# A change to a kernel

A Trainium2 kernel in Tile for eight cores. Each change is traced through the code before it is run; then its result is given, and at the end why.

## The inputs

From the reference program:

~~~python
D_MODEL = 2048
BATCH = 1
SEQ = 512
DEPTH = 1
CHUNK = 64
HEAD_DIM = 128
N_HEADS_SB = 8
N_HEADS_FOX = 8
W_SB = N_HEADS_SB * HEAD_DIM
W_FOX = N_HEADS_FOX * HEAD_DIM
MIX_WIDTH = W_SB + W_FOX
IN_COLS = 3 * W_SB + 3 * W_FOX + N_HEADS_FOX
D_FF = 4 * D_MODEL
Q_BLOCK = 128
EPS = 1e-6
kernel_name = "hybrid_stickbreaking_fox_block"
_drawn_inputs = setup_float32
def setup_float32(seed: int = 0) -> dict:
    key = jax.random.key(0)
    ks = jax.random.split(key, 12)
    f32 = jnp.float32
    x = jax.random.normal(ks[0], (BATCH, SEQ, D_MODEL), f32)
    g_attn = 1.0 + 0.05 * jax.random.normal(ks[1], (DEPTH, D_MODEL), f32)
    w_in = jax.random.normal(ks[2], (DEPTH, D_MODEL, IN_COLS), f32) * D_MODEL ** -0.5
    b_f = jax.random.uniform(ks[3], (DEPTH, N_HEADS_FOX), f32, 1.0, 4.0)
    g_out_sb = 1.0 + 0.05 * jax.random.normal(ks[4], (DEPTH, W_SB), f32)
    g_out_fox = 1.0 + 0.05 * jax.random.normal(ks[5], (DEPTH, W_FOX), f32)
    w_out = jax.random.normal(ks[6], (DEPTH, MIX_WIDTH, D_MODEL), f32) * MIX_WIDTH ** -0.5
    g_mlp = 1.0 + 0.05 * jax.random.normal(ks[7], (DEPTH, D_MODEL), f32)
    w_up = jax.random.normal(ks[8], (DEPTH, D_MODEL, D_FF), f32) * D_MODEL ** -0.5
    w_down = jax.random.normal(ks[9], (DEPTH, D_FF, D_MODEL), f32) * D_FF ** -0.5
    g_final = 1.0 + 0.05 * jax.random.normal(ks[10], (D_MODEL,), f32)
    return {"x": x, "g_attn": g_attn, "w_in": w_in, "b_f": b_f,
            "g_out_sb": g_out_sb, "g_out_fox": g_out_fox, "w_out": w_out,
            "g_mlp": g_mlp, "w_up": w_up, "w_down": w_down, "g_final": g_final}
def setup_float32(seed=0):
    import zlib
    import numpy as np
    out = dict(_drawn_inputs(seed))
    spreads = {}
    factors = {}
    for name, (base, spread) in spreads.items():
        noise = np.random.default_rng([zlib.crc32(name.encode()), seed]).standard_normal(out[name].shape)
        drawn = base * np.exp(spread * noise) if base else spread * noise
        out[name] = __import__('jax').numpy.asarray(drawn.astype(out[name].dtype))
    for name, factor in factors.items():
        out[name] = (out[name] * factor).astype(out[name].dtype)
    return out
def setup_inputs():
    return {k: jnp.asarray(v).astype(jnp.bfloat16) for k, v in setup_float32(0).items()}
~~~

## The kernel

This version passes the check below.

~~~python
import numpy as np
from concourse import mybir, bass
BF = mybir.dt.bfloat16
F32 = mybir.dt.float32
ACT = mybir.ActivationFunctionType
OP = mybir.AluOpType
AX = mybir.AxisListType
EPS = 1e-6
SCALE = 128 ** -0.5
BIG = -1.0e30
def input_shard_spec():
    a = ("core_a", "core_b", "hbm")
    return {"w_up": (None, None, a), "w_down": (None, a, None)}
def kernel(tc, ins, outs):
    nc = tc.nc
    x, w_in, w_out = ins["x"], ins["w_in"], ins["w_out"]
    w_up, w_down = ins["w_up"], ins["w_down"]
    out = outs[0]
    G8 = [list(range(8))]
    sp_pid = nc.sync.partition_id()
    tab = np.zeros((128, 16), np.float32)
    for p in range(128):
        tab[p, p % 16] = 1.0
    tab_d = nc.inline_tensor(tab)
    from contextlib import ExitStack
    es = ExitStack()
    with es:
        cp = es.enter_context(tc.sbuf_pool(name="cp", bufs=1))
        wp = es.enter_context(tc.sbuf_pool(name="wp", bufs=1))
        rp = es.enter_context(tc.sbuf_pool(name="rp", bufs=1))
        sp = es.enter_context(tc.sbuf_pool(name="sp", bufs=2))
        pp = es.enter_context(tc.psum_pool(name="pp", bufs=1))
        def ps(shape, dt=F32):
            return pp.tile(shape, dt, tag="mm", name="mm", bufs=2)
        def pz(shape, dt=F32):
            return pp.tile(shape, dt, tag="pz", name="pz", bufs=4)
        def pt_(shape, dt=F32):
            return pp.tile(shape, dt, tag="pt", name="pt", bufs=2)
        nc.scalar.preload_act_table_set("natural_log_exp_and_others")
        es.enter_context(tc.manual_schedule(engines={mybir.EngineType.PE,mybir.EngineType.DVE,mybir.EngineType.Activation}))
        early = tc.sbuf_pool(name="early", bufs=1)
        ep = early.__enter__()
        xt = []
        for i in range(4):
            xt.append(ep.tile([128, 2048], BF, name=f"x{i}"))
        def load_x(i):
            nc.sync.dma_start(out=xt[i][:], in_=x[0, i * 128:(i + 1) * 128, :])
        def load_w(dst, col, n=128):
            nc.sync.dma_start(
                out=dst,
                in_=w_in[0, :, bass.ds(sp_pid * n + col, n)].rearrange("(k p) c -> p k c", p=128))
        wq_s = ep.tile([128, 16, 128], BF, name="wq_s")
        wk_s = ep.tile([128, 16, 128], BF, name="wk_s")
        wq_f = ep.tile([128, 16, 128], BF, name="wq_f")
        wk_f = ep.tile([128, 16, 128], BF, name="wk_f")
        wvf = ep.tile([128, 16, 129], BF, name="wvf")
        wvs = ep.tile([128, 16, 128], BF, name="wvs")
        load_x(0)
        grow = cp.tile([50, 128], BF, name="grow")
        nc.sync.dma_start(out=grow[0:16, :], in_=ins["g_attn"][0].rearrange("(k p) -> k p", p=128))
        load_x(1)
        load_w(wq_f[:], 3072)
        load_x(2)
        load_x(3)
        load_w(wk_f[:], 4096)
        nc.sync.dma_start(out=grow[16:32, :], in_=ins["g_mlp"][0].rearrange("(k p) -> k p", p=128))
        nc.sync.dma_start(out=grow[32:33, :], in_=ins["g_out_sb"][0:1, bass.ds(sp_pid * 128, 128)])
        nc.sync.dma_start(out=grow[33:34, :], in_=ins["g_out_fox"][0:1, bass.ds(sp_pid * 128, 128)])
        nc.sync.dma_start(out=grow[34:50, :], in_=ins["g_final"][:].rearrange("(k p) -> k p", p=128))
        bfr = cp.tile([128, 1], BF, name="bfr")
        nc.sync.dma_start(out=bfr[:], in_=ins["b_f"][0, bass.ds(sp_pid, 1)].partition_broadcast(128))
        load_w(wvf[:, :, 0:128], 5120)
        load_w(wvf[:, :, 128:129], 6144, 1)
        load_w(wq_s[:], 0)
        load_w(wk_s[:], 1024)
        load_w(wvs[:], 2048)
        tabs = cp.tile([128, 16], F32, name="tabs")
        nc.sync.dma_start(out=tabs[:], in_=tab_d[:])
        wo = wp.tile([128, 2, 2048], BF, name="wo")
        nc.sync.dma_start(out=wo[:, 0, :], in_=w_out[0, bass.ds(sp_pid * 128, 128), :])
        nc.sync.dma_start(out=wo[:, 1, :], in_=w_out[0, bass.ds(sp_pid * 128 + 1024, 128), :])
        xr = cp.tile([64, 2048], BF, name="xr")
        for b in range(4):
            nc.sync.dma_start(out=xr[b * 16:(b + 1) * 16, :], in_=x[0, bass.ds(sp_pid * 16 + b * 128, 16), :])
        wu = []
        for c in range(4):
            t = wp.tile([128, 16, 256], BF, name=f"wu{c}")
            nc.sync.dma_start(out=t[:], in_=w_up[0, :, c * 256:(c + 1) * 256].rearrange("(k p) c -> p k c", p=128))
            wu.append(t)
        wz = cp.tile([128, 512], BF, name="wz")
        nc.vector.memset(wz[:], 0.0)
        g = nc.gpsimd
        ones = cp.tile([128, 128], BF, name="ones")
        g.memset(ones[:], 1.0)
        ident = cp.tile([128, 128], BF, name="ident")
        g.affine_select(out=ident[:], in_=ones[:], pattern=[[-1, 128]], compare_op=OP.is_equal,
                        fill=0.0, base=0, channel_multiplier=1)
        onesf = cp.tile([128, 128], F32, name="onesf")
        g.memset(onesf[:], 1.0)
        identf = cp.tile([128, 128], F32, name="identf")
        g.affine_select(out=identf[:], in_=onesf[:], pattern=[[-1, 128]], compare_op=OP.is_equal,
                        fill=0.0, base=0, channel_multiplier=1)
        epsb = cp.tile([128, 1], F32, name="epsb")
        g.memset(epsb[:], EPS)
        zer = cp.tile([128, 512], BF, name="zer")
        g.memset(zer[:], 0.0)
        nones = cp.tile([128, 128], BF, name="nones")
        g.memset(nones[:], -1.0)
        ntx = cp.tile([128, 128], BF, name="ntx")
        g.affine_select(out=ntx[:], in_=nones[:], pattern=[[1, 128]], compare_op=OP.is_ge,
                        fill=0.0, base=0, channel_multiplier=-1)
        mq = cp.tile([128, 128], BF, name="mq")
        g.affine_select(out=mq[:], in_=zer[:, 0:128], pattern=[[-1, 128]], compare_op=OP.is_ge,
                        fill=BIG, base=0, channel_multiplier=1)
        negm = cp.tile([128, 2, 256], BF, name="negm")
        g.affine_select(out=negm[:], in_=zer[:].rearrange("p (a b) -> p a b", a=2), pattern=[[-128, 2], [1, 256]],
                        compare_op=OP.is_gt, fill=BIG, base=0, channel_multiplier=-1)
        ntri = cp.tile([128, 128], BF, name="ntri")
        g.affine_select(out=ntri[:], in_=nones[:], pattern=[[-1, 128]], compare_op=OP.is_ge,
                        fill=0.0, base=0, channel_multiplier=1)
        bf32 = cp.tile([128, 1], F32, name="bf32")
        g.tensor_copy(bf32[:], bfr[:])
        esel = cp.tile([128, 16], BF, name="esel")
        g.tensor_copy(esel[:], tabs[:])
        def warm(n, w=512):
            if n:
                p = pt_([128, 512])
                for _ in range(n):
                    nc.tensor.matmul(p[:, 0:w], lhsT=wz[:, 0:128], rhs=wz[:, 0:w], start=True, stop=True)
        warm(7)
        gT = cp.tile([128, 16], F32, name="gT")
        gp = pt_([128, 64], BF)
        nc.tensor.transpose(gp[:, 0:16], grow[0:16, :], ident[0:16, 0:16])
        nc.vector.tensor_copy(gT[:], gp[:, 0:16])
        hT = [ep.tile([128, 16, 256], BF, name=f"hT{h}") for h in range(2)]
        def rstd_of(ss, n):
            lnv = sp.tile([128, 1], F32, tag="lnv", name="lnv", bufs=4)
            nc.scalar.activation(lnv[:], ss, ACT.Ln, bias=epsb[:], scale=1.0 / n)
            r = sp.tile([128, 1], F32, tag="rstd", name="rstd", bufs=4)
            nc.scalar.activation(r[:], lnv[:], ACT.Exp, scale=-0.5)
            return r
        rr = [None] * 4
        rb = cp.tile([128, 512], F32, name="rb")
        rbs = cp.tile([128, 512], F32, name="rbs")
        dgt = [None] * 4
        def norm_block(i):
            h, b = i // 2, i % 2
            for kq in range(2):
                tp = pz([128, 8, 128], BF)
                for k in range(8):
                    kk = kq * 8 + k
                    nc.tensor.transpose(tp[:, k, :], xt[i][:, kk * 128:(kk + 1) * 128], ident[:])
                if i == 1 and kq == 1:
                    for k in range(8):
                        nc.scalar.activation(hT[h][:, 8 + k, 128:256], tp[:, k, :], ACT.Copy, scale=gT[:, 8 + k:9 + k])
                else:
                    nc.vector.tensor_tensor(
                        out=hT[h][:, kq * 8:(kq + 1) * 8, b * 128:(b + 1) * 128], in0=tp[:],
                        in1=gT[:, kq * 8:(kq + 1) * 8].unsqueeze(2).to_broadcast([128, 8, 128]), op=OP.mult)
                yield
        def norm_sq(i):
            junk = sp.tile([128, 2048], BF, tag="part", name="part", bufs=2)
            ss = sp.tile([128, 1], F32, tag="ss", name="ss", bufs=4)
            nc.scalar.activation(junk[:], xt[i][:], ACT.Square, accum_out=ss[:])
            lnv = sp.tile([128, 1], F32, tag="lnv", name="lnv", bufs=4)
            nc.scalar.activation(lnv[:], ss[:], ACT.Ln, bias=epsb[:], scale=1.0 / 2048)
            r = cp.tile([128, 1], F32, name=f"rr{i}")
            nc.scalar.activation(r[:], lnv[:], ACT.Exp, scale=-0.5)
            rr[i] = r
        def norm_diag(i):
            dgt[i] = sp.tile([128, 128], F32, tag="dg", name="dg")
            nc.vector.tensor_scalar(out=dgt[i][:], in0=identf[:], scalar1=rr[i][:], scalar2=None, op0=OP.mult)
        def norm_bcast(h):
            p = pt_([128, 2, 128])
            for b in range(2):
                nc.tensor.matmul(p[:, b, :], lhsT=onesf[:], rhs=dgt[2 * h + b][:], start=(b == 0), stop=True,
                                 skip_group_check=True)
            w = slice(h * 256, (h + 1) * 256)
            nc.vector.tensor_copy(rb[:, w], p[:].rearrange("p a b -> p (a b)"))
            nc.vector.tensor_scalar(out=rbs[:, w], in0=rb[:, w], scalar1=SCALE, scalar2=None, op0=OP.mult)
        gT2 = cp.tile([128, 34], F32, name="gT2")
        def gains2():
            gp2 = pt_([128, 64], BF)
            nc.tensor.transpose(gp2[:, 0:50], grow[:, :], ident[0:50, 0:50])
            nc.vector.tensor_copy(gT2[:], gp2[:, 16:50])
        qs = cp.tile([128, 512], BF, name="qs")
        ks = cp.tile([128, 512], BF, name="ks")
        qf = cp.tile([128, 512], BF, name="qf")
        kf = cp.tile([128, 512], BF, name="kf")
        vs = [cp.tile([128, 128], BF, name=f"vs{i}") for i in range(4)]
        vf = [cp.tile([128, 128], BF, name=f"vf{i}") for i in range(4)]
        fl = [cp.tile([128, 2], F32, name=f"fl{h}") for h in range(2)]
        def qkv_t(dst, w, h, sc, pre=None):
            p = ps([128, 256])
            for k in range(16):
                nc.tensor.matmul(p[:], lhsT=w[:, k, :], rhs=hT[h][:, k, :], start=(k == 0), stop=(k == 15))
            if pre is not None:
                pre()
            nc.vector.tensor_tensor(out=dst[:, h * 256:(h + 1) * 256], in0=p[:],
                                    in1=(rbs if sc else rb)[:, h * 256:(h + 1) * 256], op=OP.mult)
        def qkv_v(i, fox_side):
            h, b = i // 2, i % 2
            n = 129 if fox_side else 128
            w = wvf if fox_side else wvs
            p = ps([128, n])
            for k in range(16):
                nc.tensor.matmul(p[:], lhsT=hT[h][:, k, b * 128:(b + 1) * 128], rhs=w[:, k, :],
                                 start=(k == 0), stop=(k == 15))
            if fox_side:
                nc.vector.tensor_scalar(out=fl[h][:, b:b + 1], in0=p[:, 128:129], scalar1=rr[i][:], scalar2=bf32[:],
                                        op0=OP.mult, op1=OP.add)
                nc.scalar.activation(vf[i][:], p[:, 0:128], ACT.Copy, scale=rr[i][:])
            else:
                nc.vector.tensor_scalar(out=vs[i][:], in0=p[:], scalar1=rr[i][:], scalar2=None, op0=OP.mult)
        lfs = []
        dgh = cp.tile([128, 4, 128], BF, name="dgh")
        dgl = cp.tile([128, 4, 128], BF, name="dgl")
        def gates(h):
            ab = sp.tile([128, 2], F32, tag="g_ab", name="g_ab")
            nc.scalar.activation(ab[:], fl[h][:], ACT.Abs)
            e = sp.tile([128, 2], F32, tag="g_e", name="g_e")
            nc.scalar.activation(e[:], ab[:], ACT.Exp, scale=-1.0)
            l = sp.tile([128, 2], F32, tag="g_l", name="g_l")
            nc.scalar.activation(l[:], e[:], ACT.Ln, bias=1.0)
            yield
            lf = sp.tile([128, 2], F32, tag="g_lf", name="g_lf")
            nc.vector.scalar_tensor_tensor(out=lf[:], in0=fl[h][:], scalar=0.0, in1=l[:], op0=OP.min, op1=OP.subtract)
            hib = cp.tile([128, 2], BF, name=f"lfh{h}")
            nc.vector.tensor_copy(hib[:], lf[:])
            lob = cp.tile([128, 2], BF, name=f"lfl{h}")
            nc.vector.tensor_tensor(out=lob[:], in0=lf[:], in1=hib[:], op=OP.subtract)
            lfs.append((hib, lob))
            yield
            cps = pt_([128, 2])
            for b in range(2):
                i = 2 * h + b
                for j in range(i + 1):
                    for t in range(2):
                        nc.tensor.matmul(cps[:, b:b + 1], lhsT=(ntx if j == i else nones)[:],
                                         rhs=lfs[j // 2][t][:, j % 2:j % 2 + 1], start=(b == 0 and j == 0 and t == 0),
                                         stop=True, skip_group_check=True)
            cs = sp.tile([128, 2], F32, tag="g_c", name="g_c")
            nc.vector.tensor_copy(cs[:], cps[:])
            chi = sp.tile([128, 2], BF, tag="g_chi", name="g_chi")
            nc.vector.tensor_copy(chi[:], cs[:])
            clo = sp.tile([128, 2], F32, tag="g_clo", name="g_clo")
            nc.vector.tensor_tensor(out=clo[:], in0=cs[:], in1=chi[:], op=OP.subtract)
            for b in range(2):
                i = 2 * h + b
                nc.vector.tensor_scalar(out=dgh[:, i, :], in0=ident[:], scalar1=cs[:, b:b + 1], scalar2=None, op0=OP.mult)
                nc.vector.tensor_scalar(out=dgl[:, i, :], in0=ident[:], scalar1=clo[:, b:b + 1], scalar2=None, op0=OP.mult)
        mixT = cp.tile([128, 4, 2, 128], BF, name="mixT")
        def head_out(h, head, o, rs):
            ss = sp.tile([128, 2], F32, tag="hss", name="hss", bufs=3)
            for b in range(2):
                junk = sp.tile([128, 128], BF, tag="hj", name="hj")
                nc.scalar.activation(junk[:], o[:, b, :], ACT.Square, accum_out=ss[:, b:b + 1],
                                     **({} if rs is None else {"scale": rs[:, b:b + 1]}))
            lnv = sp.tile([128, 2], F32, tag="hln", name="hln", bufs=3)
            nc.scalar.activation(lnv[:], ss[:], ACT.Ln, bias=epsb[:], scale=1.0 / 128)
            r = sp.tile([128, 2], F32, tag="hr", name="hr", bufs=3)
            nc.scalar.activation(r[:], lnv[:], ACT.Exp, scale=-0.5)
            yield
            on = sp.tile([128, 2, 128], BF, tag="on", name="on", bufs=3)
            for b in range(2):
                if rs is None:
                    nc.vector.tensor_scalar(out=on[:, b, :], in0=o[:, b, :], scalar1=r[:, b:b + 1], scalar2=None,
                                            op0=OP.mult)
                else:
                    nc.vector.tensor_scalar(out=on[:, b, :], in0=o[:, b, :], scalar1=r[:, b:b + 1],
                                            scalar2=rs[:, b:b + 1], op0=OP.mult, op1=OP.mult)
            yield
            tp = pt_([128, 2, 128], BF)
            for b in range(2):
                nc.tensor.transpose(tp[:, b, :], on[:, b, :], ident[:])
            nc.vector.tensor_scalar(out=mixT[:, 2 * h:2 * h + 2, head, :], in0=tp[:],
                                    scalar1=gT2[:, 16 + head:17 + head], scalar2=None, op0=OP.mult)
        def sb(h):
            n2 = h + 1
            q = qs[:, h * 256:(h + 1) * 256]
            zp, hi, lo, abt = {}, {}, {}, {}
            for jp in reversed(range(n2)):
                z = pz([128, 2, 256])
                for jj in range(2):
                    j = 2 * jp + jj
                    nc.tensor.matmul(z[:, jj, :], lhsT=ks[:, j * 128:(j + 1) * 128], rhs=q, start=(jj == 0), stop=True,
                                     skip_group_check=True)
                if jp == h:
                    nc.tensor.matmul(z[:], lhsT=ident[:], rhs=negm[:], start=False, stop=True, skip_group_check=True)
                zp[jp] = z
            def chain(jp):
                ab = sp.tile([128, 2, 256], F32, tag="ab", name="ab")
                nc.scalar.activation(ab[:], zp[jp][:], ACT.Abs)
                nc.scalar.activation(ab[:], ab[:], ACT.Exp, scale=-1.0)
                nc.scalar.activation(ab[:], ab[:], ACT.Ln, bias=1.0)
                abt[jp] = ab
            def split(jp):
                s = sp.tile([128, 2, 256], F32, tag="spl", name="spl")
                nc.vector.scalar_tensor_tensor(out=s[:], in0=zp[jp][:], scalar=0.0, in1=abt[jp][:], op0=OP.max, op1=OP.add)
                th = sp.tile([128, 2, 256], BF, tag="sphi", name="sphi", bufs=3)
                nc.vector.tensor_copy(th[:], s[:])
                tl = sp.tile([128, 2, 256], BF, tag="splo", name="splo", bufs=3)
                nc.vector.tensor_tensor(out=tl[:], in0=s[:], in1=th[:], op=OP.subtract)
                hi[jp] = th
                lo[jp] = tl
            chain(h)
            yield
            if h:
                chain(0)
            yield
            split(h)
            yield
            if h:
                split(0)
            yield
            aT = {}
            for jp in reversed(range(n2)):
                z = zp[jp]
                for jj in range(2):
                    j = 2 * jp + jj
                    seq = [(jq, t) for jq in range(j, 2 * n2) for t in ((hi, lo) if jq == j else (hi,))]
                    for jq, t in seq:
                        nc.tensor.matmul(z[:, jj, :], lhsT=(ntri[:] if jq == j else nones[:]),
                                         rhs=t[jq // 2][:, jq % 2, :], start=False, stop=True,
                                         skip_group_check=True)
                a = sp.tile([128, 2, 256], BF, tag="aT", name="aT", bufs=3)
                nc.scalar.activation(a[:], z[:], ACT.Exp)
                aT[jp] = a
                if jp:
                    yield
            yield
            o = pt_([128, 2, 128])
            for b in range(2):
                i = 2 * h + b
                for j in range(i + 1):
                    nc.tensor.matmul(o[:, b, :], lhsT=aT[j // 2][:, j % 2, b * 128:(b + 1) * 128], rhs=vs[j][:],
                                     start=(b == 0 and j == 0), stop=True, skip_group_check=True)
            yield from head_out(h, 0, o, None)
        def fox(h):
            nm = sp.tile([128, 2], F32, tag="nm", name="nm")
            p = sp.tile([128, 2, 512], BF, tag="pf", name="pf")
            s = sp.tile([128, 2], F32, tag="psm", name="psm")
            zs = []
            z = None
            for b in range(2):
                i = 2 * h + b
                nk = (i + 1) * 128
                if b == 0 or h:
                    z = pz([128, 512])
                    off = 0
                else:
                    off = 128
                first = off == 0
                zz = z[:, off:off + nk]
                nc.tensor.matmul(zz, lhsT=qf[:, i * 128:(i + 1) * 128], rhs=kf[:, 0:nk], start=first, stop=True,
                                 skip_group_check=True)
                for d in (dgh, dgl):
                    nc.tensor.matmul(zz, lhsT=ones[:], rhs=d[:, 0:i + 1, :], start=False, stop=True,
                                     skip_group_check=True)
                nc.tensor.matmul(zz[:, i * 128:nk], lhsT=ident[:], rhs=mq[:], start=False, stop=True,
                                 skip_group_check=True)
                zs.append(zz)
            for b in range(2):
                nc.vector.tensor_reduce(out=nm[:, b:b + 1], in_=zs[b], axis=AX.X, op=OP.max, negate=True)
            for b in range(2):
                nk = (2 * h + b + 1) * 128
                nc.scalar.activation(p[:, b, 0:nk], zs[b], ACT.Exp, bias=nm[:, b:b + 1], accum_out=s[:, b:b + 1])
            yield
            n = 4 * h + 3
            tp = pt_([128, n, 128], BF)
            idx = [(b, j) for b in range(2) for j in range(2 * h + b + 1)]
            for m, (b, j) in enumerate(idx):
                nc.tensor.transpose(tp[:, m, :], p[:, b, j * 128:(j + 1) * 128], ident[:])
            pT = sp.tile([128, 7, 128], BF, tag="pT", name="pT")
            nc.vector.tensor_copy(pT[:, 0:n, :], tp[:])
            rs = sp.tile([128, 2], F32, tag="prs", name="prs")
            nc.vector.reciprocal(rs[:], s[:])
            yield
            o = pt_([128, 2, 128])
            for m, (b, j) in enumerate(idx):
                nc.tensor.matmul(o[:, b, :], lhsT=pT[:, m, :], rhs=vf[j][:], start=(m == 0), stop=True,
                                 skip_group_check=True)
            yield from head_out(h, 1, o, rs)
        def fin_gen(gn):
            for _ in gn:
                pass
        rcv = [rp.tile([128, 2048], BF, name=f"rcv{b}") for b in range(4)]
        hh = [rp.tile([128, 2, 8, 16, 16], BF, name=f"hh{h}") for h in range(2)]
        wT = [cp.tile([128, 16, 16], F32, name=f"wT{b}") for b in range(4)]
        ev2 = [cp.tile([128, 16], F32, name=f"ev2_{b}") for b in range(4)]
        def a2a(cc, sem, dst, src):
            inc = cc.remote_dma_broadcast_einops(dst[:], src[:], remote_sem=sem, rearrange="R (S t) f -> S (R t) f")
            cc.wait_inc(sem, inc, acquire=[dst[:]])
        def evac4(pt, banks):
            for c in range(4):
                if c % 2 == 0:
                    nc.scalar.activation(pt[:, c * 512:(c + 1) * 512], banks[c][:], ACT.Copy)
                else:
                    nc.vector.tensor_copy(pt[:, c * 512:(c + 1) * 512], banks[c][:])
        def outproj(cc, i):
            banks = []
            for c in range(4):
                p = (ps, pz)[c % 2]([128, 512])
                for hd in range(2):
                    nc.tensor.matmul(p[:], lhsT=mixT[:, i, hd, :], rhs=wo[:, hd, c * 512:(c + 1) * 512],
                                     start=(hd == 0), stop=(hd == 1))
                banks.append(p)
            pt = sp.tile([128, 2048], BF, tag="part", name="part", bufs=2)
            evac4(pt, banks)
            a2a(cc, cc.sems[i], rcv[i], pt)
        def sum8(rc, i=None):
            y = pz([128, 16, 16])
            if i is not None:
                for k in range(16):
                    nc.tensor.matmul(y[:, k, :], lhsT=xr[:, k * 128:(k + 1) * 128], rhs=ident[0:64, i * 16:(i + 1) * 16],
                                     start=(k == 0), stop=True, skip_group_check=True)
            for k in range(16):
                nc.tensor.matmul(y[:, k, :], lhsT=rc[:, k * 128:(k + 1) * 128], rhs=esel[:],
                                 start=(k == 0 and i is None), stop=True, skip_group_check=True)
            return y
        def colsum(sq):
            part = sp.tile([128, 16], F32, tag="cs", name="cs")
            nc.vector.tensor_reduce(out=part[:], in_=sq[:].rearrange("p k t -> p t k"), axis=AX.X, op=OP.add)
            yield
            gs = pt_([128, 16])
            nc.tensor.matmul(gs[:], lhsT=onesf[:], rhs=part[:], start=True, stop=True)
            return gs
        def bk(t):
            return t[:].unsqueeze(1).to_broadcast([128, 16, 16])
        def bt(t):
            return t.unsqueeze(2).to_broadcast([128, 16, 16])
        def mid(cc, i):
            h, b = i // 2, i % 2
            y = sum8(rcv[i], i)
            xs = sp.tile([128, 16, 16], BF, tag="xs", name="xs")
            nc.vector.tensor_tensor(out=xs[:], in0=y[:], in1=bt(gT2[:, 0:16]), op=OP.mult)
            inc = cc.remote_dma_broadcast_einops(hh[h][:, b].rearrange("p r k t -> p r (k t)"),
                                                 xs[:].rearrange("p k t -> p (k t)"),
                                                 remote_sem=cc.sems[4 + i], repeat="R p f -> S p R f")
            cc.wait_inc(cc.sems[4 + i], inc, acquire=[hh[h][:, b].rearrange("p r k t -> p r (k t)")])
            sq = sp.tile([128, 16, 16], F32, tag="sqf", name="sqf")
            nc.scalar.activation(sq[:], y[:], ACT.Square)
            yield
            gs = yield from colsum(sq)
            v = sp.tile([128, 16], F32, tag="v2", name="v2")
            nc.vector.tensor_scalar(out=v[:], in0=gs[:], scalar1=1.0 / 2048, scalar2=EPS, op0=OP.mult, op1=OP.add)
            nc.vector.tensor_tensor(out=wT[i][:], in0=y[:], in1=bk(v), op=OP.mult)
            nc.vector.scalar_tensor_tensor(out=ev2[i][:], in0=v[:], scalar=EPS, in1=v[:], op0=OP.mult, op1=OP.mult)
        def up(h, u):
            for f in range(8):
                p = ps([128, 256])
                for k in range(16):
                    nc.tensor.matmul(p[:], lhsT=wu[f // 2][:, k, (f % 2) * 128:(f % 2 + 1) * 128],
                                     rhs=hh[h][:, :, :, k, :], start=(k == 0), stop=(k == 15))
                r = sp.tile([128, 256], BF, tag="ur", name="ur", bufs=3)
                nc.scalar.activation(r[:], p[:], ACT.Relu)
                t = lp.tile([128, 256], BF, tag="u", name="u", bufs=12)
                nc.vector.tensor_tensor(out=t[:], in0=r[:], in1=r[:], op=OP.mult)
                u.append(t)
                yield
        def down(cc, i, u, rcv2, hook=None, cuts=()):
            b = i % 2
            lo = 0
            pt = sp.tile([128, 2048], BF, tag="part", name="part", bufs=2)
            for c in range(4):
                p = ps([128, 512])
                for f in range(8):
                    nc.tensor.matmul(p[:], lhsT=u[f][:, b * 128:(b + 1) * 128], rhs=wd[c][:, f, :],
                                     start=(f == 0), stop=(f == 7))
                if c == 3 and cuts:
                    nc.scalar.activation(pt[:, 1536:1792], p[:, 0:256], ACT.Copy)
                    nc.vector.tensor_copy(pt[:, 1792:2048], p[:, 256:512])
                elif c % 2 == 0:
                    nc.scalar.activation(pt[:, c * 512:(c + 1) * 512], p[:], ACT.Copy)
                else:
                    nc.vector.tensor_copy(pt[:, c * 512:(c + 1) * 512], p[:])
                if c + 1 in cuts or c == 3:
                    hi = (c + 1) * 512
                    sem = cc.sems[i] if c == 3 else cc.sems[8 + cuts.index(c + 1)]
                    inc = cc.remote_dma_broadcast_einops(rcv2[i][:, lo:hi], pt[:, lo:hi], remote_sem=sem,
                                                         rearrange="R (S t) f -> S (R t) f")
                    cc.wait_inc(sem, inc, acquire=[rcv2[i][:, lo:hi]])
                    lo = hi
                if hook is not None and c in hook:
                    hook[c]()
        def final(cc, i, rcv2, fin, ks=((0, 16),)):
            y = pz([128, 16, 16])
            single = len(ks) == 1
            if single:
                sq = sp.tile([128, 16, 16], F32, tag="sqf", name="sqf")
            else:
                sq = sp.tile([128, 16, 16], BF, tag="sq", name="sq")
            s = sp.tile([128, 16, 16], F32, tag="xo", name="xo")
            sg = sp.tile([128, 16, 16], F32, tag="sg", name="sg")
            gs = None if single else pt_([128, 16])
            for k0, k1 in ks:
                for k in range(k0, k1):
                    nc.tensor.matmul(y[:, k, :], lhsT=rcv2[i][:, k * 128:(k + 1) * 128], rhs=esel[:],
                                     start=(k == 0), stop=True, skip_group_check=True)
                w = slice(k0, k1)
                nc.vector.tensor_tensor(out=s[:, w], in0=y[:, w], in1=wT[i][:, w], op=OP.add)
                nc.scalar.activation(sq[:, w], s[:, w], ACT.Square)
                nc.vector.tensor_tensor(out=sg[:, w], in0=s[:, w],
                                        in1=gT2[:, 18 + k0:18 + k1].unsqueeze(2).to_broadcast([128, k1 - k0, 16]),
                                        op=OP.mult)
                yield
                if single:
                    gs = yield from colsum(sq)
                else:
                    for k in range(k0, k1):
                        nc.tensor.matmul(gs[:], lhsT=ones[:], rhs=sq[:, k, :], start=(k == 0), stop=(k == 15))
                if k1 < 16:
                    yield
            m = sp.tile([128, 16], F32, tag="v2", name="v2")
            nc.vector.scalar_tensor_tensor(out=m[:], in0=gs[:], scalar=1.0 / 2048, in1=ev2[i][:], op0=OP.mult, op1=OP.add)
            nc.scalar.activation(m[:], m[:], ACT.Ln)
            r = sp.tile([128, 16], F32, tag="r3", name="r3")
            nc.scalar.activation(r[:], m[:], ACT.Exp, scale=-0.5)
            ft = sp.tile([128, 2, 16, 8], BF, tag="ft", name="ft")
            nc.vector.tensor_tensor(out=ft[:].rearrange("p a t c -> p c a t"),
                                    in0=sg[:].rearrange("p (c a) t -> p c a t", a=2),
                                    in1=r[:].unsqueeze(1).unsqueeze(1).to_broadcast([128, 8, 2, 16]), op=OP.mult)
            yield
            tp = pt_([128, 2, 128], BF)
            for a in range(2):
                nc.tensor.transpose(tp[:, a, :], ft[:, a, :, :].rearrange("p t c -> p (t c)"), ident[:])
            fo = sp.tile([128, 2, 128], BF, tag="fo", name="fo")
            nc.vector.tensor_copy(fo[:], tp[:])
            yield
            inc = cc.remote_dma_broadcast_einops(fin[i][:], fo[:].rearrange("p a d -> p (a d)"),
                                                 remote_sem=cc.sems[4 + i], repeat="R p f -> S p R f")
            cc.wait_inc(cc.sems[4 + i], inc, acquire=[fin[i][:]])
            nc.sync.dma_start(
                out=out[0, i * 128:(i + 1) * 128, :].rearrange("(r t) (c d) -> (t c) r d", r=8, c=8),
                in_=fin[i][:])
        with tc.collective(replica_groups=G8, shared_outs=[t[:] for t in rcv] + [t[:] for t in hh], sems=8) as cc:
            fin_gen(norm_block(0))
            norm_sq(0)
            warm(2)
            fin_gen(norm_block(1))
            norm_sq(1)
            norm_sq(2)
            norm_sq(3)
            warm(7)
            def pre01():
                n2 = norm_block(2)
                next(n2)
                norm_diag(0)
                norm_diag(1)
                fin_gen(n2)
                norm_bcast(0)
            def pre23():
                norm_diag(2)
                norm_diag(3)
                norm_bcast(1)
            qkv_t(qf, wq_f, 0, 1, pre01)
            fin_gen(norm_block(3))
            gains2()
            warm(6)
            ga, gb = gates(0), gates(1)
            s0, s1 = sb(0), sb(1)
            f0, f1 = fox(0), fox(1)
            m0, m1, m2, m3 = [mid(cc, i) for i in range(4)]
            qkv_t(kf, wk_f, 0, 0)
            qkv_t(qf, wq_f, 1, 1, pre23)
            qkv_t(kf, wk_f, 1, 0)
            qkv_t(qs, wq_s, 0, 1)
            qkv_t(ks, wk_s, 0, 0)
            qkv_v(0, 1)
            next(s0)
            qkv_v(1, 1)
            next(ga)
            qkv_v(2, 1)
            next(ga)
            qkv_v(3, 1)
            next(gb)
            fin_gen(ga)
            qkv_t(qs, wq_s, 1, 1)
            next(gb)
            next(s0)
            next(s0)
            next(f0)
            qkv_t(ks, wk_s, 1, 0)
            fin_gen(gb)
            next(s0)
            next(s0)
            next(s1)
            next(s1)
            next(f1)
            qkv_v(0, 0)
            next(f0)
            qkv_v(1, 0)
            next(s0)
            next(s1)
            qkv_v(2, 0)
            next(f0)
            next(s0)
            next(s1)
            qkv_v(3, 0)
            next(f0)
            fin_gen(s0)
            next(s1)
            next(f1)
            fin_gen(f0)
            outproj(cc, 0)
            next(s1)
            next(f1)
            outproj(cc, 1)
            next(s1)
            next(f1)
            next(s1)
            next(m0)
            fin_gen(f1)
            fin_gen(s1)
            next(m1)
            outproj(cc, 2)
            next(m0)
            next(m1)
            outproj(cc, 3)
            fin_gen(m0)
            fin_gen(m1)
            early.__exit__(None, None, None)
            lp = es.enter_context(tc.sbuf_pool(name="lp", bufs=1))
            wd = [lp.tile([128, 8, 512], BF, name=f"wd{c}") for c in range(4)]
            fin = [lp.tile([128, 8, 256], BF, name=f"fin{b}") for b in range(4)]
            u0 = []
            g0 = up(0, u0)
            next(g0)
            next(m2)
            next(g0)
            next(m2)
            next(m3)
            next(g0)
            fin_gen(m2)
            next(m3)
            for c in range(4):
                nc.vector.tensor_copy(wd[c][0:1, 0, 0:1], ident[0:1, 0:1])
            for c in range(4):
                nc.sync.dma_start(out=wd[c][:], in_=w_down[0, :, c * 512:(c + 1) * 512].rearrange("(k p) c -> p k c", p=128))
            next(g0)
            fin_gen(m3)
            fin_gen(g0)
        rcv2 = rcv
        with tc.collective(replica_groups=G8, shared_outs=[t[:] for t in rcv2] + [t[:] for t in fin], sems=9) as cc:
            down(cc, 0, u0, rcv2)
            down(cc, 1, u0, rcv2)
            u1 = []
            g1 = up(1, u1)
            e0, e1, e2 = [final(cc, i, rcv2, fin) for i in range(3)]
            e3 = final(cc, 3, rcv2, fin, ((0, 12), (12, 16)))
            next(g1)
            next(e0)
            next(g1)
            next(e0)
            next(e1)
            next(g1)
            next(e0)
            next(e1)
            next(g1)
            fin_gen(e0)
            next(e1)
            next(g1)
            fin_gen(e1)
            fin_gen(g1)
            down(cc, 2, u1, rcv2)
            down(cc, 3, u1, rcv2, {0: lambda: next(e2), 1: lambda: next(e2), 2: lambda: next(e2), 3: lambda: next(e2)}, (3,))
            next(e3)
            next(e3)
            fin_gen(e2)
            fin_gen(e3)
~~~

## The check

Each version is built for the chip and then run in the instruction-level simulator with its race detector on. The run must end, and the outputs must be finite and agree with the reference within bounds. A version can fail by a data race, a semaphore race, a deadlock, NaN or inf, wrong values, a read of memory that it has not written, or a refusal by the build. The simulator fills memory that was never written with NaN and refuses most reads of bytes that still belong to an earlier tile. Tile gives a tile its slot at its first write; tiles of one tag take their slots in the order in which the code first writes them, while other ready work may be reordered; a deadlock over slots is found when the kernel is built. The race detector takes semaphore waits and drains, with what follows from them, as order. Queue order serves between TensorE's matmuls and transposes, except in the row-tile case below; on another engine it does not order a compute instruction's write after an earlier compute instruction's read, whatever the distance. It also counts as data races, when nothing orders them, two engines on one PSUM bank and 32-partition quadrant, reads included; two matmuls from different row tiles of one tiling mode into one bank and quadrant; and two Pool instructions in which different Q7 cores both read or both write the same 16 partitions, the cores being counted from each operand's start partition. A wait on an engine's compute instruction covers its earlier compute instructions. Most reads of SBUF or PSUM bytes last written under another tensor's name are refused, padding included.

## Change 1, to the kernel above

~~~diff
--- before.py
+++ after.py
@@ -45,10 +45,13 @@
             xt.append(ep.tile([128, 2048], BF, name=f"x{i}"))
         def load_x(i):
             nc.sync.dma_start(out=xt[i][:], in_=x[0, i * 128:(i + 1) * 128, :])
-        def load_w(dst, col, n=128):
-            nc.sync.dma_start(
-                out=dst,
-                in_=w_in[0, :, bass.ds(sp_pid * n + col, n)].rearrange("(k p) c -> p k c", p=128))
+        def load_w(dst, col, n=128, parts=1):
+            st = 16 // parts
+            for a in range(0, 16, st):
+                nc.sync.dma_start(
+                    out=dst[:, a:a + st, :],
+                    in_=w_in[0, a * 128:(a + st) * 128, bass.ds(sp_pid * n + col, n)]
+                    .rearrange("(k p) c -> p k c", p=128))
         wq_s = ep.tile([128, 16, 128], BF, name="wq_s")
         wk_s = ep.tile([128, 16, 128], BF, name="wk_s")
         wq_f = ep.tile([128, 16, 128], BF, name="wq_f")
@@ -59,10 +62,10 @@
         grow = cp.tile([50, 128], BF, name="grow")
         nc.sync.dma_start(out=grow[0:16, :], in_=ins["g_attn"][0].rearrange("(k p) -> k p", p=128))
         load_x(1)
-        load_w(wq_f[:], 3072)
+        load_w(wq_f[:], 3072, parts=2)
         load_x(2)
         load_x(3)
-        load_w(wk_f[:], 4096)
+        load_w(wk_f[:], 4096, parts=2)
         nc.sync.dma_start(out=grow[16:32, :], in_=ins["g_mlp"][0].rearrange("(k p) -> k p", p=128))
         nc.sync.dma_start(out=grow[32:33, :], in_=ins["g_out_sb"][0:1, bass.ds(sp_pid * 128, 128)])
         nc.sync.dma_start(out=grow[33:34, :], in_=ins["g_out_fox"][0:1, bass.ds(sp_pid * 128, 128)])
@@ -143,21 +146,20 @@
         rb = cp.tile([128, 512], F32, name="rb")
         rbs = cp.tile([128, 512], F32, name="rbs")
         dgt = [None] * 4
-        def norm_block(i):
+        def norm_block(i, kq, eng):
             h, b = i // 2, i % 2
-            for kq in range(2):
-                tp = pz([128, 8, 128], BF)
-                for k in range(8):
-                    kk = kq * 8 + k
-                    nc.tensor.transpose(tp[:, k, :], xt[i][:, kk * 128:(kk + 1) * 128], ident[:])
-                if i == 1 and kq == 1:
-                    for k in range(8):
-                        nc.scalar.activation(hT[h][:, 8 + k, 128:256], tp[:, k, :], ACT.Copy, scale=gT[:, 8 + k:9 + k])
-                else:
-                    nc.vector.tensor_tensor(
-                        out=hT[h][:, kq * 8:(kq + 1) * 8, b * 128:(b + 1) * 128], in0=tp[:],
-                        in1=gT[:, kq * 8:(kq + 1) * 8].unsqueeze(2).to_broadcast([128, 8, 128]), op=OP.mult)
-                yield
+            tp = pz([128, 8, 128], BF)
+            for k in range(8):
+                kk = kq * 8 + k
+                nc.tensor.transpose(tp[:, k, :], xt[i][:, kk * 128:(kk + 1) * 128], ident[:])
+            if eng:
+                for k in range(kq * 8, kq * 8 + 8):
+                    nc.scalar.activation(hT[h][:, k, b * 128:(b + 1) * 128], tp[:, k % 8, :], ACT.Copy,
+                                         scale=gT[:, k:k + 1])
+            else:
+                nc.vector.tensor_tensor(
+                    out=hT[h][:, kq * 8:(kq + 1) * 8, b * 128:(b + 1) * 128], in0=tp[:],
+                    in1=gT[:, kq * 8:(kq + 1) * 8].unsqueeze(2).to_broadcast([128, 8, 128]), op=OP.mult)
         def norm_sq(i):
             junk = sp.tile([128, 2048], BF, tag="part", name="part", bufs=2)
             ss = sp.tile([128, 1], F32, tag="ss", name="ss", bufs=4)
@@ -367,7 +369,7 @@
                 nc.scalar.activation(p[:, b, 0:nk], zs[b], ACT.Exp, bias=nm[:, b:b + 1], accum_out=s[:, b:b + 1])
             yield
             n = 4 * h + 3
-            tp = pt_([128, n, 128], BF)
+            tp = (pz if h else pt_)([128, n, 128], BF)
             idx = [(b, j) for b in range(2) for j in range(2 * h + b + 1)]
             for m, (b, j) in enumerate(idx):
                 nc.tensor.transpose(tp[:, m, :], p[:, b, j * 128:(j + 1) * 128], ident[:])
@@ -397,7 +399,7 @@
                     nc.scalar.activation(pt[:, c * 512:(c + 1) * 512], banks[c][:], ACT.Copy)
                 else:
                     nc.vector.tensor_copy(pt[:, c * 512:(c + 1) * 512], banks[c][:])
-        def outproj(cc, i):
+        def outproj(i):
             banks = []
             for c in range(4):
                 p = (ps, pz)[c % 2]([128, 512])
@@ -407,6 +409,8 @@
                 banks.append(p)
             pt = sp.tile([128, 2048], BF, tag="part", name="part", bufs=2)
             evac4(pt, banks)
+            return pt
+        def send(cc, i, pt):
             a2a(cc, cc.sems[i], rcv[i], pt)
         def sum8(rc, i=None):
             y = pz([128, 16, 16])
@@ -534,29 +538,31 @@
                 out=out[0, i * 128:(i + 1) * 128, :].rearrange("(r t) (c d) -> (t c) r d", r=8, c=8),
                 in_=fin[i][:])
         with tc.collective(replica_groups=G8, shared_outs=[t[:] for t in rcv] + [t[:] for t in hh], sems=8) as cc:
-            fin_gen(norm_block(0))
+            norm_block(0, 0, 0)
+            norm_block(0, 1, 1)
+            warm(1)
+            norm_block(1, 0, 0)
+            norm_block(1, 1, 0)
             norm_sq(0)
-            warm(2)
-            fin_gen(norm_block(1))
             norm_sq(1)
-            norm_sq(2)
-            norm_sq(3)
-            warm(7)
+            warm(3)
             def pre01():
-                n2 = norm_block(2)
-                next(n2)
+                norm_block(2, 0, 0)
+                norm_block(2, 1, 0)
                 norm_diag(0)
                 norm_diag(1)
-                fin_gen(n2)
                 norm_bcast(0)
             def pre23():
+                norm_sq(2)
+                norm_sq(3)
                 norm_diag(2)
                 norm_diag(3)
                 norm_bcast(1)
             qkv_t(qf, wq_f, 0, 1, pre01)
-            fin_gen(norm_block(3))
+            norm_block(3, 0, 0)
+            norm_block(3, 1, 1)
             gains2()
-            warm(6)
+            warm(3)
             ga, gb = gates(0), gates(1)
             s0, s1 = sb(0), sb(1)
             f0, f1 = fox(0), fox(1)
@@ -587,36 +593,40 @@
             next(s1)
             next(s1)
             next(f1)
+            next(s1)
             qkv_v(0, 0)
             next(f0)
             qkv_v(1, 0)
+            next(s1)
+            qkv_v(2, 0)
             next(s0)
-            next(s1)
-            qkv_v(2, 0)
             next(f0)
+            qkv_v(3, 0)
+            next(s1)
+            next(f1)
             next(s0)
-            next(s1)
-            qkv_v(3, 0)
             next(f0)
+            next(s1)
             fin_gen(s0)
-            next(s1)
+            fin_gen(f0)
+            p0 = outproj(0)
+            send(cc, 0, p0)
             next(f1)
-            fin_gen(f0)
-            outproj(cc, 0)
-            next(s1)
-            next(f1)
-            outproj(cc, 1)
+            p1 = outproj(1)
+            send(cc, 1, p1)
             next(s1)
             next(f1)
             next(s1)
             next(m0)
             fin_gen(f1)
             fin_gen(s1)
+            p2 = outproj(2)
             next(m1)
-            outproj(cc, 2)
+            send(cc, 2, p2)
             next(m0)
+            p3 = outproj(3)
+            send(cc, 3, p3)
             next(m1)
-            outproj(cc, 3)
             fin_gen(m0)
             fin_gen(m1)
             early.__exit__(None, None, None)
@@ -663,7 +673,8 @@
             fin_gen(e1)
             fin_gen(g1)
             down(cc, 2, u1, rcv2)
-            down(cc, 3, u1, rcv2, {0: lambda: next(e2), 1: lambda: next(e2), 2: lambda: next(e2), 3: lambda: next(e2)}, (3,))
+            down(cc, 3, u1, rcv2, {1: lambda: next(e2), 2: lambda: next(e2), 3: lambda: next(e2)}, (3,))
+            next(e2)
             next(e3)
             next(e3)
             fin_gen(e2)
~~~

### Trace

1. Hunks in order.
 - `load_w` gains `parts`; `wq_f` and `wk_f` load as two DMAs each.
 - `norm_block(i, kq, eng)` becomes a plain function: one tag `pz` tile per call, with `eng` choosing ACT or DVE to write `hT`.
 - `fox(1)` takes its transpose tile from tag `pz` instead of `pt`.
 - `outproj` loses the send and returns `pt`; `send` calls `a2a`.
 - The opening order changes: `norm_sq(2)` and `norm_sq(3)` go into `pre23`, and warm counts drop.
 - The `s0/s1/f0/f1/m*` steps are reordered.
 - The `down(cc, 3, ...)` hooks lose key 0, and one `next(e2)` follows the call.

2. `load_w`. With `parts=1`, `st=16` and the loop runs once with a=0: `dst[:, 0:16, :]` from rows 0:2048, as before. With `parts=2`, `st=8`: a=0 takes rows 0:1024 into k 0..7, and a=8 takes rows 1024:2048 into k 8..15. In "(k p) c -> p k c" the row is k*128+p, so chunk a+k lands in plane a+k. The gate column passes `wvf[:, :, 128:129]`, shape [128,16,1], sliced to itself. Every byte the matmuls read is written, and Tile tracks both DMAs on the tile.

3. `norm_block`. Does the index into `tp` match? For kq=1, eng=1, k runs 8..15, the source is `tp[:, k % 8, :]` = 0..7, the destination is `hT[h][:, k, ...]`, and the scale is `gT[:, k:k+1]`, a [128,1] fp32 operand. The transposes put xt chunk kq*8+k in slot k. First trip: chunk 8 in slot 0, to plane 8, gain 8. Last: chunk 15, slot 7, plane 15, gain 15. All of (0,0), (0,1), (1,0), (1,1), (2,0), (2,1), (3,0), (3,1) are called once, so `hT` is fully written. Each tile is 8*128*2 = 2048 bytes, one bank, read by one engine only, so ACT and DVE do not meet in a bank.

4. Opening order and `pz`. Four slots serve the calls on blocks 0 and 1. Block 2's two tiles come in `pre01` and need the slots of (0,0) and (0,1), whose readers are earlier on DVE and ACT. `pre01` runs after qf's matmuls into tag `mm`, but before its evacuation. Nothing inside it takes `mm`, and `norm_bcast(0)` takes `pt`. The evacuation reads `rbs`, written just before on DVE. No cycle forms.

5. Is `rr[i]` set before use? `norm_sq(0)` and `norm_sq(1)` precede `qkv_t(qf, wq_f, 0, 1, pre01)`, which calls `norm_diag(0)` and `norm_diag(1)`. `pre23` calls `norm_sq(2)` and `norm_sq(3)` before `norm_diag(2)` and `norm_diag(3)`. `qkv_v(2,1)` comes later. The `dg` tag has 2 slots; diags 2 and 3 need those that `norm_bcast(0)` read earlier. `rb` columns 256:512 are first read by qf's h=1 evacuation, after `pre23`. `part` junk tiles rotate on ACT alone.

6. Generator counts. `sb(0)` yields 7 times: chain, empty, split, empty, exp, statistics, `on`. `sb(1)` yields 8. `fox` yields 4. New run: s0 reaches 5 and s1 reaches 2 before f1's first step; s1=3 (split 1); `qkv_v(0,0)`; f0=2; `qkv_v(1,0)`; s1=4 (split 0); `qkv_v(2,0)`; s0=6; f0=3; `qkv_v(3,0)`; s1=5; f1=2; s0=7; f0=4; s1=6; both h=0 generators end; outproj 0; f1=3; outproj 1; s1=7; f1=4; s1=8; m0=1; f1 and s1 end. No `next` overruns a generator. s0=6 reads `vs[0]` and `vs[1]`, both written. s1=7 reads `vs[0..3]`, all written. The jp=1 exponent at s1=5 follows both splits.

7. `pt`, two slots. f0=2 takes its tp and frees it by the copy in the same step. s0=6 writes o, and f0=3 writes the second o: both slots are live. Would f1=2 block there, since s0=7 and f0=4, which free them, come afterwards on DVE? With `pt_` it would. The line `tp = (pz if h else pt_)([128, n, 128], BF)` moves it to `pz`, so the question becomes step 8's. Then s0=7 and f0=4 free both, the two mixT transposes take one each, f1=3 and s1=7 hold one each, and f1=4 and s1=8 free them before the closing transposes.

8. `pz` across the heads. Order: s0's z, f0's z, s1's z1 and z0, then f1's two. f1's pair needs slots of s0 (last read by the exponent at s0=5) and f0 (last read at f0=1), both earlier. At f1=2 the live ones could be z1, z0 and f1's pair. z1's last reader is `nc.scalar.activation(a[:], z[:], ACT.Exp)` at s1=5, just before f1=2, and f1's own were read by its step 1. So a slot frees without anything queued behind it. The tile is 7*128*2 = 1792 bytes, inside a bank. z0 is still held, for s1=6, and gets its own matmuls there.

9. SBUF tags. `ab` (2): the third chain needs s0's, released at s0=3. `sphi`, `splo`, `aT` have 3 slots for 3 users. `spl` (2): the third, at s1=4, needs s0's, already read. `on` (3): the fourth user, s1=8, needs s0's, read when s0 ended. `hss`, `hln` and `hr` (3): the fourth user, s1=7, follows s0=7, where s0's `r` is last read. `pf`, `pT`, `nm`, `psm`, `prs` have two users each.

10. `outproj` and `send`. `mixT` planes 0 and 1 are complete before outproj 0. After m0=1, y0 is live in `pz`. outproj 2 takes two more, evacuated by `evac4`; m1=1 takes y1; outproj 3 needs two, and those of outproj 2 were read earlier on DVE. `part` has 2 slots: p2 needs p0's, whose send is already traced, and p3 needs p1's. Collective order is sems 0, 1, 4, 5, 2, 3, the same sequence as before, so no semaphore gains a new increment or loses a wait. m1's `rcv[1]` depends on send 1, which precedes it on every core, so no cross-core cycle appears.

11. Are mids closed properly? m0 takes nexts before p2 and before p3; m1 before `send(cc, 2, p2)` and after `send(cc, 3, p3)`; then `fin_gen` on both. Their `gs` in `pt` finds the slots free.

12. Tail. `hook is not None and c in hook` with keys 1, 2, 3 gives e2=1, 2, 3 (sum, colsum part, `ft`), and the extra `next(e2)` gives 4 (`fo`). e3 takes two, then both finish. `rcv2[2]` was sent by `down(cc, 2, ...)`. `pt` holds e2's tp, freed by `fo`, and e3's gs. The order of collective calls is unchanged.

13. Forecast. The riskiest new access is f1's transpose tile in `pz` while z0 of `sb(1)` is still held. It closes because f1's own score tiles were read by its step 1; z1's exponent at s1=5 is issued before it too. No fault was found, and the rest is reordering with each producer still ahead of its reader; a pass is expected.

Verdict before the run: it passes the check (chance of passing: 88 in 100).

### Result

The version passed the check.

## Why change 1 passed

A near version deadlocked:

~~~text
concourse.bass_interp.DeadlockException: Deadlock detected!
Tile pt_883 (needed by I-884, InstMatmult from kernel.py::375) is waiting for a slot of tag 'pt' (without tag= or offset=, a tile's tag is its name) of pool 'pp' (bufs=2); all of that tag's slots are held by pt_832, pt_845.
If the tiles on a line above must be live at the same time, raise bufs= for their tag or give some of them another tag.
Core 0, ins I-885, InstMatmult from kernel.py::375 deadlocked waiting for instruction I-884, InstMatmult from kernel.py::375 to start in instruction I-885
[cut]
~~~

From that version to this one:

~~~diff
--- before.py
+++ after.py
@@ -370,5 +370,5 @@
             yield
             n = 4 * h + 3
-            tp = pt_([128, n, 128], BF)
+            tp = (pz if h else pt_)([128, n, 128], BF)
             idx = [(b, j) for b in range(2) for j in range(2 * h + b + 1)]
             for m, (b, j) in enumerate(idx):
~~~

The change moves `next(f1)`, its second step, ahead of the `next(s0)` and `next(f0)` that reach s0's seventh and f0's fourth step. At that point both `pt` slots hold the `o` tiles written at s0=6 and f0=3. Their last readers are the `on` multiplies in `head_out`, on DVE at s0=7 and f0=4. PE, ACT and DVE follow the written order under `tc.manual_schedule`. A third `pt` tile there would therefore wait for readers queued behind its own transposes and `pT` copy.

The line that keeps it right is `tp = (pz if h else pt_)([128, n, 128], BF)`. In `pz`, z1 was last read by the exponent at s1=5 and f1's score tiles at f1=1, so a slot comes free. The tile is 7*128*2 = 1792 bytes.

The near version differs only there, with `pt_` for both halves. Its message says `pt_883` waits for tag `pt` (bufs=2), held by `pt_832` and `pt_845`, at I-884, the transpose in `fox`. The message does not name the holders' lines, but in the written order the two `o` tiles are the only `pt` tiles with a reader still to come at that place. The rule, that a tile of a full tag waits for a release, comes from the message. The build finds this, so no program reaches a chip.

The trace in hindsight. The forecast was right. Step 7 decided it: it asked whether f1=2 would block on `pt`, and answered "With `pt_` it would", which the near version's message bears out. Step 8 then closed the move to `pz`. Recounted: 7 and 8 yields for `sb`, 4 for `fox`, 4 `pz` slots against z1, z0 and f1's pair, 1792 bytes, and the semaphore order 0, 1, 4, 5, 2, 3. One sentence of step 5 is false and harmless: `rb` columns 256:512 are first read inside `norm_bcast(1)`, by the multiply that writes `rbs`, and qf's h=1 evacuation reads `rbs`, not `rb`, because `sc` is 1; both still follow the write. The pass settles, for the checker, the slot doubts of steps 4, 7, 8, 9 and 10 and the tail order of step 12. No step rested on left-out lines.

To carry over. When a change advances a generator step in hand-ordered code, list the tiles of its tag that are live at the new place and check that each slot it needs has its last reader written earlier; if not, see whether another tag has a slot already released.
